# A change to a kernel

A Trainium2 kernel in raw Bass. Each change is traced through the code before it is run; then its result is given, and at the end why.

## The inputs

From the reference program:

~~~python
D_MODEL = 1024
BATCH = 1
SEQ = 512
DEPTH = 2
N_A_LAYERS = DEPTH // 2
N_B_LAYERS = DEPTH - N_A_LAYERS
D_FF = 2816
RMS_EPS = 1e-6
RWKV_HEAD_DIM = 64
RWKV_HEADS = D_MODEL // RWKV_HEAD_DIM
D_DECAY_LORA = 64
D_AAA_LORA = 64
D_MV_LORA = 32
D_GATE_LORA = 64
GN_EPS = 64e-5
DIL_GROUPS = ((128, 1), (512, 4), (2048, 16))
N_GROUPS = len(DIL_GROUPS)
ATTN_HEAD_DIM = 64
ATTN_HEADS = D_MODEL // ATTN_HEAD_DIM
Q_WIDTH = N_GROUPS * ATTN_HEADS * ATTN_HEAD_DIM
NEG_INF = -1e30
kernel_name = "rwkv7_yoco_dilated_macaron"
_drawn_inputs = setup_inputs
def setup_inputs(seed: int = 0) -> dict:
    key = jax.random.key(seed)
    ks = iter(jax.random.split(key, 40))
    f32 = jnp.float32
    D, F, NA, NB = D_MODEL, D_FF, N_A_LAYERS, N_B_LAYERS
    H, N = RWKV_HEADS, RWKV_HEAD_DIM
    def nrm(shape, scale):
        return jax.random.normal(next(ks), shape, f32) * scale
    def gain(shape):
        return 1.0 + nrm(shape, 0.02)
    def unif(shape, lo, hi):
        return jax.random.uniform(next(ks), shape, f32, lo, hi)
    return {
        "x": nrm((BATCH, SEQ, D), 1.0),
        "ffn_norm": gain((DEPTH, 2, D)),
        "ffn_w_in": nrm((DEPTH, 2, D, 2 * F), D ** -0.5),
        "ffn_w_out": nrm((DEPTH, 2, F, D), F ** -0.5),
        "mix_norm": gain((DEPTH, D)),
        "rwkv_mu": unif((NA, 6, D), 0.0, 1.0),
        "rwkv_w_rkv": nrm((NA, 3, D, D), D ** -0.5),
        "rwkv_w0": unif((NA, D), -5.0, -1.0),
        "rwkv_w1": nrm((NA, D, D_DECAY_LORA), D ** -0.5),
        "rwkv_w2": nrm((NA, D_DECAY_LORA, D), 0.1 * D_DECAY_LORA ** -0.5),
        "rwkv_a0": nrm((NA, D), 0.1),
        "rwkv_a1": nrm((NA, D, D_AAA_LORA), D ** -0.5),
        "rwkv_a2": nrm((NA, D_AAA_LORA, D), 0.5 * D_AAA_LORA ** -0.5),
        "rwkv_v0": 1.0 + nrm((NA - 1, D), 0.1),
        "rwkv_v1": nrm((NA - 1, D, D_MV_LORA), D ** -0.5),
        "rwkv_v2": nrm((NA - 1, D_MV_LORA, D), 0.5 * D_MV_LORA ** -0.5),
        "rwkv_g1": nrm((NA, D, D_GATE_LORA), D ** -0.5),
        "rwkv_g2": nrm((NA, D_GATE_LORA, D), D_GATE_LORA ** -0.5),
        "rwkv_k_k": 0.85 + nrm((NA, D), 0.05),
        "rwkv_k_a": 1.0 + nrm((NA, D), 0.05),
        "rwkv_r_k": nrm((NA, H, N), 0.1),
        "rwkv_ln_w": gain((NA, D)),
        "rwkv_ln_b": nrm((NA, D), 0.02),
        "rwkv_w_o": nrm((NA, D, D), D ** -0.5),
        "kv_norm": gain((D,)),
        "w_kv": nrm((D, 2 * Q_WIDTH), D ** -0.5),
        "k_norm": gain((N_GROUPS, ATTN_HEAD_DIM)),
        "attn_w_q": nrm((NB, D, Q_WIDTH), D ** -0.5),
        "q_norm": gain((NB, N_GROUPS, ATTN_HEAD_DIM)),
        "attn_w_o": nrm((NB, ATTN_HEADS * ATTN_HEAD_DIM, D), (ATTN_HEADS * ATTN_HEAD_DIM) ** -0.5),
    }
def setup_inputs(seed=0):
    import zlib
    import numpy as np
    out = dict(_drawn_inputs(seed))
    spreads = {}
    factors = {'ffn_norm': 3.323,
     'mix_norm': 2.884,
     'rwkv_w1': 8.0,
     'rwkv_w2': 8.0,
     'rwkv_k_k': 3.06,
     'rwkv_ln_w': 5.329,
     'rwkv_ln_b': 5.223,
     'kv_norm': 8.0,
     'k_norm': 8.0,
     'q_norm': 8.0}
    for name, (base, spread) in spreads.items():
        noise = np.random.default_rng([zlib.crc32(name.encode()), seed]).standard_normal(out[name].shape)
        drawn = base * np.exp(spread * noise) if base else spread * noise
        out[name] = __import__('jax').numpy.asarray(drawn.astype(out[name].dtype))
    for name, factor in factors.items():
        out[name] = (out[name] * factor).astype(out[name].dtype)
    return out
~~~

## The kernel

This version passes the check below. Parts that the changes do not touch are left out, as marked.

~~~python
from contextlib import ExitStack
import numpy as np
import concourse.bass as bass
from concourse import mybir
F32 = mybir.dt.float32
F32R = mybir.dt.float32r
ALU = mybir.AluOpType
ACT = mybir.ActivationFunctionType
AX = mybir.AxisListType
BF16 = mybir.dt.bfloat16
NEG = -1e30
P = 128
SLOTS = 4
LEAD = SLOTS - 1
CHUNK = 1024
KV_PHASE = 3
LEVELS = 6
ORDER = """
# ... lines 19 to 25 left out
    bs-1.0 state+0.1 lift+0.5 kk+2.0 inv-1.3 zs-2.5 decay-2.5 pend+0.0 ylo-1.0 gp-2.0 decay-2.6 zs-2.6
# ... lines 27 to 29 left out
EARLY = ("zwza", "tw", "ta", "dec", "undec", "pscan", "uscan", "pend", "tk", "kkp", "kk", "kka", "kp", "ara", "arr",
# ... lines 31 to 33 left out
def rwkv_steps(pairs, chunks):
    order = []
    for entry in ORDER.split():
        place, n = entry.split(".")
        at = max(place.find("+"), place.find("-"))
        order.append((place[:at], int(place[at:]), int(n)))
    steps = []
    for i in range(-3, pairs + 3):
        for kind, ahead, n in order:
# ... lines 43 to 45 left out
            elif q == pairs and kind in SPLIT_AT:
# ... lines 47 to 49 left out
    last = max(steps.index(("s", pairs - 1, chunks - 1)), steps.index(("gp", pairs - 2, 0)),
               steps.index(("ytp", pairs - 2, 0)))
# ... lines 52 to 56 left out
def build(nc, a, out, lo=0, upto=99):
    x_in = a["x"]
    _, T, D = x_in.shape
    KT = D // P
    FF = a["ffn_w_out"].shape[2]
    FT = FF // P
    TB = T // P
    EPS = 1e-6
    GROUPS = FT // 2
    G_CHUNKS = KT // 2
    FFN_CHUNKS = GROUPS * G_CHUNKS + FT
    assert T == 512 and D == 1024 and FT % 2 == 0 and GROUPS % 2 == 1 and (FT - 2) % SLOTS == 0
    ctx = ExitStack()
    with ctx:
        def sb(name, shape, dt=F32):
            return ctx.enter_context(nc.sbuf_tensor(name, shape, dt))
        def sem(name):
            return ctx.enter_context(nc.semaphore(name))
        GN_EPS = 64e-5
        psum = ctx.enter_context(nc.psum_tensor("bank", [P, 8, 512], F32))
        bank = [psum[:, i, :] for i in range(8)]
        def tensors(stack, **shapes):
            return [stack.enter_context(nc.sbuf_tensor(n, [P, *sh], dt)) for n, (sh, dt) in shapes.items()]
        CH, HD = 64, 64
        NC, UNITS = T // CH, 2 * TB
# ... lines 82 to 84 left out
        x, w_hi, ident, ones, par, stat, umask, lmask, ident2, head_ind = tensors(
            ctx, x=((KT, T), F32), w_hi=((SLOTS, CHUNK), F32R), ident=((P,), F32), ones=((P,), F32),
# ... lines 87 to 93 left out
        w_lo, square, ssq, rstd, diag = tensors(
            ctx, w_lo=((SLOTS, CHUNK), F32R), square=((2, T), F32), ssq=((T,), F32), rstd=((T,), F32),
            diag=((TB, P), F32))
        with ExitStack() as c:
            xg_hi, xg_lo, hid_hi, hid_lo, gate, up = tensors(
                c, xg_hi=((KT, T), F32R), xg_lo=((KT, T), F32R), hid_hi=((FT, T), F32R), hid_lo=((FT, T), F32R),
# ... lines 100 to 102 left out
        with ExitStack() as c:
# ... lines 104 to 107 left out
            with ExitStack() as c2:
                (tw, ta, dec, undec, resets, pcum, yt, ysq, ys, state, decayed, zs, cst, bs, units_k, ktok, inv_u, ln_w, bv,
                 _, ar, sel, ucum, kk, tk, pend) = tensors(
# ... lines 111 to 115 left out
                    sel=((KT, P), F32), ucum=((NC, CH + 1), F32), kk=((T,), F32), tk=((T,), F32), pend=((3, NC), F32))
# ... lines 117 to 122 left out
        NG = a["k_norm"].shape[0]
        HEADS = D // HD
        with ExitStack() as c:
# ... lines 126 to 130 left out
            with ExitStack() as c3:
                (spread_w,) = tensors(c3, spread_w=((2, 2, TB, 2, HD), F32))
# ... lines 133 to 156 left out
        for name in ("kv_norm", "rwkv_w0", "rwkv_a0", "rwkv_k_k", "rwkv_k_a", "rwkv_r_k", "rwkv_ln_w", "rwkv_ln_b"):
# ... lines 158 to 160 left out
            elif name != "kv_norm":
                v = v[0]
            vectors.append((name, v))
        for i, (name, _) in enumerate(vectors):
# ... lines 165 to 191 left out
        EVENTS = dict(
            exps=2, scan=4, kk=1, tk=1, kka=1, kp=1, ar=2, bk=2, pend=1, rk=1, bs=1,
# ... lines 194 to 205 left out
        id_zero = sem("id_zero")
        const_ready = sem("const_ready")
        w_landed = [[sem(f"w_landed{i}_{h}") for h in range(2)] for i in range(SLOTS)]
        w_hi_ready = sem("w_hi_ready")
        w_lo_ready = sem("w_lo_ready")
        w_used = sem("w_used")
        x_new = sem("x_new")
        sq_ready = sem("sq_ready")
        ssq_ready = sem("ssq_ready")
        xg_hi_ready = sem("xg_hi_ready")
        xg_lo_ready = sem("xg_lo_ready")
        ms_ready = sem("ms_ready")
        var_ready = sem("var_ready")
        inv_ready = sem("inv_ready")
        root_ready = sem("root_ready")
        diag_ready = sem("diag_ready")
        spread_done = sem("spread_done")
        rstd_ready = sem("rstd_ready")
        rstd_step = sem("rstd_step")
        squares_spread = sem("squares_spread")
        gate_scaled = sem("gate_scaled")
        up_scaled = sem("up_scaled")
        silu_done = sem("silu_done")
        hid_done = sem("hid_done")
        hid_hi_ready = sem("hid_hi_ready")
        hid_lo_ready = sem("hid_lo_ready")
        out_done = sem("out_done")
        y_turned = sem("y_turned")
        y_ready = sem("y_ready")
        y_right_ready = sem("y_right_ready")
        y_stored = sem("y_stored")
        stored = [sem(f"stored{i}") for i in range(2)]
        keys_landed = [[sem(f"keys_landed{i}_{g}") for g in range(3)] for i in range(2)]
        values_landed = [[sem(f"values_landed{i}_{g}") for g in range(3)] for i in range(2)]
        (staged_even, staged_odd, v_even, v_odd, group_normed, group_turned, group_squared, group_summed,
         group_inv, group_var, group_root, gains_ready, attn_mask_step, attn_const, negmax_ready,
         scores_done, p_ready, pv_done, converted, merged, exps_ready, weights_ready,
         w_spread, weighted, o_hi_ready, o_lo_ready, spread_source, picked_done) = [sem(n) for n in (
             "staged_even", "staged_odd", "v_even", "v_odd", "group_normed", "group_turned",
             "group_squared", "group_summed", "group_inv", "group_var", "group_root", "gains_ready", "attn_mask_step",
             "attn_const", "negmax_ready", "scores_done", "p_ready", "pv_done", "converted", "merged",
             "exps_ready", "weights_ready", "w_spread", "weighted", "o_hi_ready", "o_lo_ready", "spread_source", "picked_done")]
        u_copied = [sem(f"u_copied{f}") for f in range(2)]
        turn_done = [sem(f"turn_done{i}") for i in range(2)]
        turn_read = [sem(f"turn_read{i}") for i in range(2)]
        def plus(const, i, step):
            return const if i is None else i * step + const
        def load_chunk(sp, c, halves, i=None, step=0):
            s = c % SLOTS
            if i is not None or c >= SLOTS:
                sp.wait_ge(w_lo_ready, plus(c - SLOTS + 1, i, step))
            for h, (src, place) in enumerate(halves):
                sp.dma_start(place(w_raw[:, s, :]), src).then_inc(w_landed[s][h], 16)
# ... lines 259 to 261 left out
        def column_halves(srcs):
            return [(src, lambda slot, h=h: slot.rearrange("p (kt n) -> p kt n", kt=2)[:, :, h * 256:(h + 1) * 256])
                    for h, src in enumerate(srcs)]
        def split_hi(act, c, i=None, step=0):
            s = c % SLOTS
            for h in range(2):
                act.wait_ge(w_landed[s][h], plus((c // SLOTS + 1) * 16, i, step * 16 // SLOTS))
            if i is not None or c >= SLOTS:
                act.wait_ge(w_used, plus(c - SLOTS + 1, i, step))
            act.activation(w_hi[:, s, :], w_raw[:, s, :], ACT.Copy).then_inc(w_hi_ready, 1)
        def split_lo(pool, c, i=None, step=0):
            s = c % SLOTS
            pool.wait_ge(w_hi_ready, plus(c + 1, i, step))
            pool.tensor_tensor(w_lo[:, s, :], w_raw[:, s, :], w_hi[:, s, :].bitcast(F32),
# ... lines 276 to 292 left out
        def products(pe, o, s, w0, x_hi, x_lo, start, stop):
            hi, lo = w_hi[:, s, w0:w0 + P], w_lo[:, s, w0:w0 + P]
            pe.matmul(o, hi, x_hi, start=start, stop=False)
            pe.matmul(o, hi, x_lo, start=False, stop=False)
            return pe.matmul(o, lo, x_hi, start=False, stop=stop)
        def products_turned(pe, o, s, w0, x_hi, x_lo, start, stop):
            hi, lo = w_hi[:, s, w0:w0 + 512], w_lo[:, s, w0:w0 + 512]
# ... lines 300 to 302 left out
        def place(ph, m):
            return ph["order"].index(m)
        def update_dve(dve, ph):
            u, p, st = ph["update"], ph["prep"], ph["stat"]
            def new_x(i):
                m = ph["order"][i]
                if u == 0:
                    dve.wait_ge(x_turned, i + 1)
                    dve.tensor_copy(x[:, m], bank[m][:, :]).then_inc(x_new, 1)
                    return
                if i == KT - 1:
                    dve.wait_ge(w_used, ph["c0"])
                elif ph["order"] == IN_ORDER:
                    dve.wait_ge(out_done, ph["outs"] + i + 1)
                elif i == 3:
                    dve.wait_ge(w_used, ph["c0"] - G_CHUNKS)
                else:
                    dve.wait_ge(out_done, ph["outs"] + i + 1 - i // 4)
                dve.scalar_tensor_tensor(x[:, m], bank[m][:, :], ph["scale"], x[:, m],
                                         ALU.mult, ALU.add).then_inc(x_new, 1)
            def low(i):
                m = ph["order"][i]
                dve.wait_ge(xg_hi_ready, KT * p + i + 1)
                dve.scalar_tensor_tensor(xg_lo[:, m], x[:, m], col(ph["gain"], m), xg_hi[:, m].bitcast(F32),
# ... lines 327 to 334 left out
            first, ahead = (0, 4) if ph["order"] == IN_ORDER else (4, 2)
            if u is not None:
                for i in range(first):
# ... lines 338 to 341 left out
                if first:
                    low(first - 1)
                    add_squares(first - 1)
                for i in range(first, first + ahead):
# ... lines 346 to 348 left out
            for i in range(first, KT):
                if p is not None:
                    low(i)
                if u is not None and i + ahead < KT:
                    new_x(i + ahead)
                if ph["ssq"] is not None:
                    add_squares(i)
        def update_act(act, ph, first=0, end=KT):
            u, p, st = ph["x"], ph["prep"], ph["stat"]
            for i in range(first, end):
                m = ph["order"][i]
                act.wait_ge(x_new, KT * u + i + 1)
                if ph["update"] is None:
                    act.wait_ge(w_used, ph["c0"] - QKV_CHUNKS + m // 2 + 1)
                if p is not None:
                    act.activation(xg_hi[:, m], x[:, m], ACT.Copy, scale=col(ph["gain"], m)).then_inc(xg_hi_ready, 1)
                if st is not None:
# ... lines 366 to 370 left out
        def columns(ph):
            return TB if ph is mix0 else 2 * TB
        def mean_square_pe(pe, ph, b):
            if b == 0:
                pe.wait_ge(ssq_ready, KT * (ph["ssq"] + 1))
                pe.wait_ge(x_new, KT * (ph["x"] + 1))
            ts = slice(b * P, (b + 1) * P) if b < TB else slice(b - TB, T, TB)
# ... lines 378 to 380 left out
        def spread_squares_pe(pe, ph):
            pe.wait_ge(ssq_ready, KT * (ph["ssq"] + 1))
            pe.wait_ge(x_new, KT * (ph["x"] + 1))
            if ph["cols"] is not None:
                pe.wait_ge(var_ready, ph["cols"] + 1)
            pe.matmul(bank[7][:, :], ones[:, :], ssq[:, :], start=True, stop=True).then_inc(squares_spread, 1)
        def rstd_dve(dve, ph):
            n = ph["rstd"]
# ... lines 389 to 391 left out
            dve.tensor_scalar(rstd[:, :], bank[7][:, :], 1.0 / D, EPS, ALU.mult, ALU.add).then_inc(rstd_step, 1)
            dve.wait_ge(rstd_step, 2 * n + 1)
            dve.reciprocal(rstd[:, :], rstd[:, :]).then_inc(rstd_step, 1)
        def rstd_act(act, ph):
            act.wait_ge(rstd_step, 2 * (ph["rstd"] + 1))
            act.activation(rstd[:, :], rstd[:, :], ACT.Sqrt).then_inc(rstd_ready, 1)
# ... lines 398 to 402 left out
        def columns_dve(dve, ph):
# ... lines 404 to 410 left out
            if ph is not mix0:
# ... lines 412 to 420 left out
        PAIRS = GROUPS // 2
        IN_ORDER = tuple(range(KT))
        STEP = 2 * G_CHUNKS
        def peeled(ph):
            return int(ph["nth"] == 0)
        def ffn_load(sp, ph):
# ... lines 427 to 429 left out
            def group(c, g, i=None, js=range(G_CHUNKS)):
                for j in js:
                    load_chunk(sp, c + j, column_halves([
                        w_in[:, 2 * j:2 * j + 2, h, bass.ds(g * 256, 256)] for h in range(2)]), i, STEP)
# ... lines 434 to 437 left out
            if ph["update"] is None:
                for gi in range(len(KV_GROUPS) - 2, len(KV_GROUPS)):
                    store_group(sp, plan[KV_PHASE - lo], gi)
            with sp.Fori(0, PAIRS) as i:
                for u in range(2):
                    group(c0 + G_CHUNKS * (u + 1), i * 2 + (u + 1), i)
            c1 = c0 + GROUPS * G_CHUNKS
            load_chunk(sp, c1, row_halves(w_out[0:P, :]))
            with sp.Fori(0, (FT - 2) // SLOTS) as i:
                for u in range(SLOTS):
                    load_chunk(sp, c1 + 1 + u, row_halves(w_out[bass.ds(i * (SLOTS * P) + (1 + u) * P, P), :]), i, SLOTS)
            load_chunk(sp, c1 + FT - 1, row_halves(w_out[(FT - 1) * P:FT * P, :]))
        def ffn_act(act, ph):
            n, c0 = ph["n"], ph["c0"]
            base = ph["nth"] * FT
            def silus(t, i=None):
                for f in range(2):
                    act.wait_ge(gate_scaled, plus(base + t + f + 1, i, 4))
                    act.activation(gate[:, f], gate[:, f], ACT.Silu).then_inc(silu_done, 1)
                for f in range(2):
                    act.wait_ge(hid_done, plus(base + t + f + 1, i, 4))
                    act.activation(hid_hi[:, bass.ds(plus(t + f, i, 4), 1), :], up[:, f:f + 1, :],
                                   ACT.Copy).then_inc(hid_hi_ready, 1)
            if ph["update"] is None:
                for i in range(2):
                    act.wait_ge(stored[i], 16 * (len(KV_GROUPS) // 2))
            def two_groups(i=None):
                for u in range(2):
                    for j in range(G_CHUNKS):
                        split_hi(act, c0 + SLOTS + G_CHUNKS * u + j, i, STEP)
# ... lines 468 to 472 left out
            for j in range(G_CHUNKS - 1):
                split_hi(act, c0 + SLOTS + STEP * PAIRS + j)
            silus(FT - 2)
            c1 = c0 + LEAD + GROUPS * G_CHUNKS
            split_hi_run(act, c1, min(FT, CHUNKS - c1))
        def ffn_dve(dve, ph):
            n, c0 = ph["n"], ph["c0"]
            base = ph["nth"] * FT
            def evacuate(t, half, i=None):
                dve.wait_ge(w_used, plus(c0 + G_CHUNKS * (t // 2 + 1), i, STEP))
                for f in range(2):
                    dve.tensor_tensor(gate[:, f], bank[4 * half + f][:, :], rstd[:, :],
                                      ALU.mult).then_inc(gate_scaled, 1)
                for f in range(2):
                    if i is not None or base + t > 0:
                        dve.wait_ge(hid_lo_ready, plus(base + t, i, 4))
                    dve.tensor_tensor(up[:, f], bank[4 * half + 2 + f][:, :], rstd[:, :],
                                      ALU.mult).then_inc(up_scaled, 1)
                for f in range(2):
                    dve.wait_ge(silu_done, plus(base + t + f + 1, i, 4))
                    dve.wait_ge(up_scaled, plus(base + t + f + 1, i, 4))
                    dve.tensor_tensor(up[:, f], gate[:, f], up[:, f], ALU.mult).then_inc(hid_done, 1)
                for f in range(2):
                    dve.wait_ge(hid_hi_ready, plus(base + t + f + 1, i, 4))
                    tile = bass.ds(plus(t + f, i, 4), 1)
                    dve.tensor_tensor(hid_lo[:, tile, :], up[:, f:f + 1, :], hid_hi[:, tile, :].bitcast(F32),
                                      ALU.subtract).then_inc(hid_lo_ready, 1)
            dve.wait_ge(rstd_ready, ph["rstd"] + ph["copied"] + 1)
# ... lines 501 to 504 left out
                for u in range(2):
                    evacuate(2 * u, u, i)
            evacuate(FT - 2, 0)
        def ffn_pool(pool, ph):
            c = ph["c0"] + LEAD
            split_lo_run(pool, c, min(FFN_CHUNKS, CHUNKS - c))
        def ffn_pe(pe, ph):
            n, c0 = ph["n"], ph["c0"]
            base = ph["nth"] * FT
            if ph["update"] is None:
                pe.wait_ge(v_even, 2 * (KEYS_GROUPS - 1))
                pe.wait_ge(v_odd, 2 * (KEYS_GROUPS - 1))
            def group(c, g, half, i=None, first=False):
                for j in range(G_CHUNKS):
                    s = (c + j) % SLOTS
                    pe.wait_ge(w_lo_ready, plus(c + j + 1, i, STEP))
                    if j == 0 and g > 0 and (i is not None or base + g > 1):
                        pe.wait_ge(up_scaled, plus(base + 2 * (g - 1), i, 4))
                    for kk in range(2):
                        k = 2 * j + kk
                        if first:
                            pe.wait_ge(xg_lo_ready, KT * ph["prep"] + place(ph, k) + 1)
                        for m in range(4):
                            if first and k == 0:
                                pe.wait_ge(x_new, KT * ph["x"] + place(ph, m) + 1)
                            if half == 1 and k == 0 and m == 3:
                                pe.wait_ge(rstd_step, 2 * ph["rstd"] + 1)
                            last = products(pe, bank[4 * half + m][:, :], s, kk * 512 + m * P,
                                            xg_hi[:, k], xg_lo[:, k], k == 0, k == KT - 1)
                        if first and ph["stat"] is not None and j == 2 and kk == 0:
                            spread_squares_pe(pe, ph)
                    last.then_inc(w_used, 1)
            group(c0, 0, 0, first=True)
            if ph["update"] is None:
                pe.wait_ge(v_even, 2 * KEYS_GROUPS)
                pe.wait_ge(v_odd, 2 * KEYS_GROUPS)
            if peeled(ph):
                for u in range(2):
                    group(c0 + G_CHUNKS * (u + 1), u + 1, 1 - u)
            with pe.Fori(peeled(ph), PAIRS) as i:
                for u in range(2):
                    group(c0 + G_CHUNKS * (u + 1), u + 1, 1 - u, i)
            c1 = c0 + GROUPS * G_CHUNKS
            def rows(c, k, order, start=False, stop=False, i=None):
                s = c % SLOTS
                pe.wait_ge(w_lo_ready, plus(c + 1, i, SLOTS))
                tile = bass.ds(plus(k, i, SLOTS), 1)
                for m in order:
                    if start:
                        pe.wait_ge(up_scaled, base + FT - (2 if m >= 4 else 0))
                        pe.wait_ge(hid_lo_ready, base + FT - 2)
                    last = products(pe, bank[m][:, :], s, m * P, hid_hi[:, tile, :], hid_lo[:, tile, :],
                                    start, stop)
                    if stop and m < KT - 1:
                        last.then_inc(out_done, 1)
                last.then_inc(w_used, 1)
            rows(c1, 0, [4, 5, 6, 7, 0, 1, 2, 3], start=True)
            with pe.Fori(0, (FT - 2) // SLOTS) as i:
                for u in range(SLOTS):
                    if u == SLOTS - 1:
                        pe.wait_ge(hid_lo_ready, base + FT)
                    rows(c1 + 1 + u, 1 + u, range(KT), i=i)
            rows(c1 + FT - 1, FT - 1, range(KT), stop=True)
        def start_load(sp, load_chunks):
            for b in range(TB):
                sp.dma_start(x_rows[:, b, :], x_in[0, b * P:(b + 1) * P, :]).then_inc(x_landed[b], 16)
            load_chunks(range(1))
            for first, n, v in PAR_LOADS:
                sp.dma_start(par_rows[first % P:first % P + n * KT, first // P, :],
                             v.rearrange("(k p) -> k p", p=P)).then_inc(par_landed, 16)
            for i, v in enumerate((a["k_norm"], a["q_norm"][0])):
                row = PAR_QK - P + i * NG
                for half in range(2):
                    sp.dma_start(par_rows[row:row + NG, 1, half * HD:(half + 1) * HD], v).then_inc(par_landed, 16)
            load_chunks(range(1, G_CHUNKS))
        def start_pool(pool):
            pool.memset(ident[:, :], 0.0).then_inc(id_zero, 1)
            pool.wait_ge(id_zero, 1)
            pool.affine_select(out=ident[:, :], in_=ident[:, :], compare_op=ALU.not_equal, fill=1.0, base=0,
                               pattern=[[-1, P]], channel_multiplier=1).then_inc(const_ready, 1)
            pool.memset(ones[:, :], 1.0).then_inc(const_ready, 1)
        def start_pe(pe):
# ... lines 587 to 594 left out
            pe.wait_ge(x_new, 2)
# ... lines 596 to 605 left out
        HD = 64
        PAIRS_H = D // P
        CH = 64
        NC = T // CH
# ... lines 610 to 642 left out
        def mix_hi_act(act, n, c0):
            s = n % RING
            act.wait_ge(mix_ready, n + 1)
            if n >= RING:
                act.wait_ge(w_used, c0 + n - RING + 1)
# ... lines 648 to 653 left out
        def lora_places(own):
            return ((MIX_W, lora_wa[:, 1 - own, :, 0:HD]), (MIX_A, lora_wa[:, 1 - own, :, HD:P]),
                    (MIX_G, lora_g[:, :, (1 - own) * HD:(2 - own) * HD]))
        def scale_lora_dve(dve):
            dve.wait_ge(lora_landed, 16 * 3)
            for _, own in lora_places(1):
                gain = par[:, PAR["mix0"]:PAR["mix0"] + KT]
                dve.tensor_tensor(own, own, gain.unsqueeze(2).to_broadcast([P, KT, HD]), ALU.mult).then_inc(rwkv_const, 1)
            dve.wait_ge(rwkv_const, 6 + 3)
            for (j, own), (_, shifted) in zip(lora_places(1), lora_places(0)):
                mu = par[:, PAR[f"mu{j}"]:PAR[f"mu{j}"] + KT]
                dve.tensor_tensor(shifted, own, mu.unsqueeze(2).to_broadcast([P, KT, HD]), ALU.mult
# ... lines 666 to 669 left out
        def before_rwkv_dve(dve, ph):
# ... lines 671 to 681 left out
            dve.wait_ge(w_used, ph["c0"] - FT)
# ... lines 683 to 686 left out
        def rwkv_load(sp, ph):
# ... lines 688 to 690 left out
            sp.wait_ge(w_used, c0 - FT)
            for (_, own), name in zip(lora_places(1), ("rwkv_w1", "rwkv_a1", "rwkv_g1")):
                sp.dma_start(own, a[name][0].rearrange("(k p) n -> p k n", p=P)).then_inc(lora_landed, 16)
            sp.wait_ge(x_new, KT * (ph["x"] + 1))
            sp.dma_start(lora2[0:HD, 0], a["rwkv_w2"][0]).then_inc(lora_landed, 16)
            sp.dma_start(lora2[HD:P, 0], a["rwkv_a2"][0]).then_inc(lora_landed, 16)
            sp.dma_start(lora2[HD:P, 1], a["rwkv_g2"][0]).then_inc(lora_landed, 16)
            for i, w in enumerate([1, 0, 2]):
                for k in range(0 if i else LEAD, KT):
                    load_chunk(sp, c0 + i * KT + k, row_halves(a["rwkv_w_rkv"][0, w, k * P:(k + 1) * P, :]))
            sp.wait_ge(w_used, c0 + 3 * KT)
            for hh in range(2):
                src = a["rwkv_ln_w"][0].rearrange("(q h d) -> h q d", h=2, d=HD)[hh].unsqueeze(0)
                sp.dma_start(ln_w[head(1 - hh)], src.to_broadcast([CH, KT, HD])).then_inc(lora_landed, 16)
# ... lines 705 to 707 left out
        inorms_padded = lora_u[0:HD, 1, :]
# ... lines 709 to 722 left out
        def rwkv_project_act(act, ph):
# ... lines 724 to 727 left out
            act.activation(rstd[:, :], bank[5][:, :], ACT.Copy).then_inc(rstd_ready, 1)
            mix_act(act, 0, c0)
            for t in range(MIX_TILES):
                if t + 1 < RING:
                    mix_act(act, t + 1, c0)
                elif t >= RING:
# ... lines 734 to 758 left out
        def value_halves(m, odd):
            rows = slice(odd * CH, (odd + 1) * CH)
            src = bank[m][rows, :].rearrange("p (q h d) -> p q h d", h=2, d=HD)
            res = []
            for hh in range(2):
                dst = slice((1 - hh) * CH, (2 - hh) * CH)
                res.append((v2[dst, m % 2 * 4:m % 2 * 4 + 4, 2 * (m // 2) + odd, :], src[:, :, hh, :]))
            return res
        def copy_values_act(act, c0):
            for m in range(8):
                if m < 7:
                    act.wait_ge(projected, 14 + m + 1)
                else:
                    act.wait_ge(w_used, c0 + 3 * KT)
                for dst, src in value_halves(m, 0):
                    act.activation(dst, src, ACT.Copy).then_inc(v_even_copied, 1)
        def copy_values_dve(dve, c0):
            for m in range(8):
                if m < 7:
                    dve.wait_ge(projected, 14 + m + 1)
                else:
                    dve.wait_ge(w_used, c0 + 3 * KT)
                for dst, src in value_halves(m, 1):
                    dve.tensor_copy(dst, src).then_inc(v_odd_copied, 1)
        def lora_act(act):
            act.wait_ge(lora_added, 1)
            act.activation(lora_u[0:HD, 0], lora_u[0:HD, 0], ACT.Tanh).then_inc(lora_ready, 1)
            act.wait_ge(lora_scaled, 3)
            act.activation(lora_u[HD:P, 1], k_sq[0:HD, 1], ACT.Copy).then_inc(lora_ready, 1)
            act.wait_ge(lora_added, 2)
            act.activation(lora_u[HD:P, 1], lora_u[HD:P, 1], ACT.Sigmoid).then_inc(lora_ready, 1)
        def lora_scale_dve(dve):
            for n, (dst, b) in enumerate(((lora_u[:, 0], 0), (k_sq[:, 0], 2), (k_sq[:, 1], 1))):
                dve.wait_ge(lora_summed, (1, 3, 2)[n])
                dve.tensor_tensor(dst, bank[b][:, :], rstd[:, :], ALU.mult).then_inc(lora_scaled, 1)
            dve.wait_ge(lora_scaled, 2)
            dve.tensor_tensor(lora_u[:, 0, 1:T], lora_u[:, 0, 1:T], k_sq[:, 0, 0:T - 1], ALU.add).then_inc(lora_added, 1)
        def lora_gate_dve(dve):
            dve.wait_ge(lora_ready, 2)
            dve.tensor_tensor(lora_u[HD:P, 1, 1:T], k_sq[HD:P, 1, 0:T - 1], lora_u[HD:P, 1, 1:T],
                              ALU.add).then_inc(lora_added, 1)
        def copy_projection(act, i, c0):
            for m in range(8):
                if m < 7:
                    act.wait_ge(projected, 7 * i + m + 1)
                else:
                    act.wait_ge(w_used, c0 + KT * (i + 1))
                act.activation((k_all, r_all)[i][:, m], bank[m][:, :], ACT.Copy).then_inc(projection_copied, 1)
        def rwkv_project_dve(dve, ph):
            dve.wait_ge(rwkv_const, RWKV_CONSTS)
            dve.wait_ge(spread_done, 1)
            for k in range(KT + 2):
                if k == 0:
                    dve.wait_ge(rstd_ready, 1 + 1)
                if k < KT:
                    dve.scalar_tensor_tensor(h[:, k, 1:T + 1], x[:, k], col(ph["h_gain"], k), rstd[:, :],
# ... lines 815 to 827 left out
            for n in range(RING, MIX_TILES):
                mix_dve(dve, n)
                mix_lo_dve(dve, n)
                if n == 2 * KT + LEAD:
                    for half in range(2):
                        pscan_dve(dve, 0, half)
                    dve.wait_ge(norm_summed, 1)
                    for half in range(2):
                        uscan_dve(dve, 0, half)
# ... lines 837 to 842 left out
        def rwkv_project_pe(pe, ph):
            c0 = ph["c0"]
            pe.wait_ge(rwkv_const, RWKV_CONSTS)
            for k in range(KT):
                for n, (b, w) in enumerate(((0, lora_wa[:, 0, k]), (1, lora_g[:, k]), (2, lora_wa[:, 1, k]))):
                    pe.wait_ge(x_new, KT * ph["x"] + (n if k == 0 else k) + 1)
# ... lines 849 to 856 left out
            def row(i, k, ms):
# ... lines 858 to 861 left out
                for m in ms:
# ... lines 863 to 865 left out
                    elif k == 0:
                        pe.wait_ge(projection_copied, 8 * (i - 1) + m + 1)
                    if i < 2:
                        last = products(pe, bank[m][:, :], s, m * P, mix_hi[:, slot], mix_lo[:, slot], k == 0, k == KT - 1)
# ... lines 870 to 876 left out
            for i in range(2):
                for k in range(KT):
                    row(i, k, FIRST_BANKS if i == k == 0 else range(8)).then_inc(w_used, 1)
# ... lines 880 to 890 left out
            after_read(pe, 0, "kk")
            for k in range(3):
                row(2, k, (0,)).then_inc(w_used, 1)
            for k in range(3, KT):
                row(2, k, range(8)).then_inc(w_used, 1)
        steps = rwkv_steps(PAIRS_H, NC)
        WORK = dict(zwza=["zw", "za"], kkp=["kk"], bsp=["bs"], un=["ub", "uk"], tu=["btok", "ktok"], ba=["ba0", "ba1"],
                    flip=["flip"], ytp=["yt"], gp=["gate"])
        work_order = [(0, "zw"), (0, "za"), (0, "kk")]
        for kind, q, n in steps:
            work_order += [(q, f"{w}{n}" if kind in ("un", "flip") else w) for w in WORK.get(kind, [])]
        work_at = {w: i for i, w in enumerate(work_order)}
# ... lines 903 to 906 left out
        for i, w in enumerate(work_order):
# ... lines 908 to 914 left out
        READS = dict(act=dict(tw=["zw"], ta=["za"], bs=["bs"], btok=["btok"], ktok=["ktok"], baa=["ba0"], ys=["yt"],
                              inv=["flip"]),
                     dve=dict(kk=["kk"], amb=["ub"], amk=["uk"], bad=["ba1"], yg=["gate"]))
        read_at = {(0, "zw"): ("act", 1), (0, "za"): ("act", 2), (0, "kk"): ("dve", 1)}
# ... lines 919 to 940 left out
        def need(eng, name, q, n=None):
            per = EVENTS[name]
            if q >= 0 and per * q + (per if n is None else n) > 0:
                eng.wait_ge(S[name], per * q + (per if n is None else n))
        def done(ins, name):
            ins.then_inc(S[name], 1)
        def head(hh):
            return slice(hh * CH, (hh + 1) * CH)
# ... lines 949 to 966 left out
        def zwza_pe(pe, q, _):
            work_free(pe, q, "zw")
            work_free(pe, q, "za")
            pe.matmul(work_bank(q, "zw")[:, :], lora2[0:HD, 0, q * P:(q + 1) * P], lora_u[0:HD, 0],
                      start=True, stop=True).then_inc(work_done, 1)
            pe.matmul(work_bank(q, "za")[:, :], lora2[HD:P, 0, q * P:(q + 1) * P], lora_u[HD:P, 0],
# ... lines 973 to 989 left out
        def half_scan(dve, out, factors, n):
            part = slice(n * NC // 2, (n + 1) * NC // 2)
            done(dve.tensor_tensor_scan(flat(out[:, part, :]), flat(factors[:, part, :]), flat(resets[:, part, :]),
# ... lines 993 to 1011 left out
        def kkp_pe(pe, q, _):
# ... lines 1013 to 1015 left out
            work_free(pe, q, "kk")
            pe.matmul(work_bank(q, "kk")[:, :], sel[0:HD, q, :], inorms_padded,
                      start=True, stop=True).then_inc(work_done, 1)
        def kk_dve(dve, q, _):
            work_full(dve, q, "kk")
            need(dve, "kka", q - 1)
            need(dve, "ar", q - 1, 1)
            ins = dve.scalar_tensor_tensor(kk[:, :], k_all[:, q], col("rwkv_k_k", q), work_bank(q, "kk")[:, :],
                                           ALU.mult, ALU.mult)
            read_work(ins, q, "kk")
        def kka_dve(dve, q, _):
            after_read(dve, q, "kk")
            after_read(dve, q, "za")
            need(dve, "tk", q)
            done(dve.scalar_tensor_tensor(ta[:, :], ta[:, :], 1.0, kk[:, :], ALU.add, ALU.mult), "kka")
        def kp_pool(pool, q, _):
            need(pool, "tk", q)
            after_read(pool, q, "kk")
            done(pool.tensor_tensor(k_all[:, q], k_all[:, q], tk[:, :], ALU.mult), "kp")
        def ara_dve(dve, q, _):
            need(dve, "scan", q, 2)
            after_read(dve, q, "kk")
            need(dve, "y", q - 3)
            done(dve.scalar_tensor_tensor(ar[:, 2 - q % 3, :, 0, :], pcum[:, :, 0:CH], -2.0, chunks(kk[:, :]),
# ... lines 1040 to 1068 left out
        def un_pe(pe, q, n):
# ... lines 1070 to 1073 left out
            for c in range(4 * n, 4 * n + 4):
                for hh in range(2):
                    for which, w in enumerate(("ub", "uk")):
# ... lines 1077 to 1417 left out
        def pool_masks(pool):
# ... lines 1419 to 1426 left out
            for i in range(2):
                chain(pool.affine_select(out=umask[:, i], in_=umask[:, i], compare_op=ALU.is_ge if i else ALU.is_gt, fill=0.0,
                                         base=0, pattern=[[1, P]], channel_multiplier=-1))
# ... lines 1430 to 1448 left out
        def pool_select(pool, ph):
            pool.wait_ge(norm_summed, 1)
            pool.memset(sel[0:HD, :, :], 0.0).then_inc(sel_ready, 1)
            pool.wait_ge(sel_ready, 2)
            m = sel[0:HD, :, :].rearrange("p q (h d) -> p q h d", h=2)
            pool.affine_select(out=m, in_=m, compare_op=ALU.not_equal, fill=0.5, base=0,
                               pattern=[[-2, KT], [-1, 2], [0, HD]], channel_multiplier=1).then_inc(sel_ready, 1)
# ... lines 1456 to 1464 left out
        def rwkv_dve(dve, ph):
            rwkv_project_dve(dve, ph)
            copy_values_dve(dve, ph["c0"])
            dve.wait_ge(w_used, ph["c0"] + 3 * KT)
# ... lines 1469 to 1491 left out
        def rwkv_pe(pe, ph):
# ... lines 1493 to 1497 left out
            def wo_rows(k, ms):
                pe.wait_ge(w_lo_ready, c0 + k + 1)
                need(pe, "y_lo", k)
                for m in ms:
# ... lines 1502 to 1507 left out
                    if k == KT - 1 and m < KT - 1:
                        last.then_inc(out_done, 1)
# ... lines 1510 to 1519 left out
            for k in range(SLOTS):
                wo_rows(k, late).then_inc(w_used, 1)
            for k in range(SLOTS, KT):
                wo_rows(k, range(KT)).then_inc(w_used, 1)
        COLS = 512
# ... lines 1525 to 1537 left out
        def qkv_source(kind, g, hf, j):
            w, first = (a["attn_w_q"][0], 0) if kind == "q" else (a["w_kv"], 0 if kind == "k" else NG * D)
            first += g * D + hf * COLS
            return [(w[(2 * j + kk) * P:(2 * j + kk + 1) * P, first:first + COLS],
                     lambda slot, kk=kk: slot[:, kk * COLS:(kk + 1) * COLS]) for kk in range(2)]
# ... lines 1543 to 1570 left out
        def regroup_act(act, ph, gi, j):
            if gi != first_regrouped(ph) - 1:
                return
            act.wait_ge(w_used, ph["c0"] + gi * QKV_CHUNKS + j + 1)
# ... lines 1575 to 1577 left out
        def regroup_dve(dve, ph, gi):
            if gi != first_regrouped(ph) - 1:
                return
            for k in range(KT):
                dve.wait_ge(xg_hi_ready, KT * ph["prep2"] + k + 1)
                dve.scalar_tensor_tensor(regrouped(xg_lo[:, k]), strided(x[:, k]), col(ph["gain"], k),
                                         regrouped(xg_hi[:, k].bitcast(F32)), ALU.mult, ALU.subtract).then_inc(xg_lo_ready, 1)
# ... lines 1585 to 1601 left out
        def qkv_pe(pe, ph):
            for gi, grp in enumerate(ph["groups"]):
                for j in range(QKV_CHUNKS):
                    c = ph["c0"] + gi * QKV_CHUNKS + j
                    pe.wait_ge(w_lo_ready, c + 1)
                    for kk in range(2):
# ... lines 1608 to 1612 left out
                        for b in range(TB):
                            if k == 0:
                                if gi == 0:
                                    pe.wait_ge(x_new, KT * ph["x"] + b + 1)
                                banks_free(pe, ph, gi, b)
                                if gi == 1 and b == TB - 1:
                                    pe.wait_ge(var_ready, ph["cols"] + 1)
                                    if ph["groups"] is KV_GROUPS:
                                        pe.wait_ge(rstd_step, 2 * ph["rstd"] + 1)
# ... lines 1622 to 1626 left out
                    last.then_inc(w_used, 1)
# ... lines 1628 to 1638 left out
        def qkv_act(act, ph):
            act.wait_ge(root_ready, ph["cols"] + 1)
            for gi, (kind, g, hf) in enumerate(ph["groups"]):
# ... lines 1642 to 1651 left out
                act.wait_ge(w_used, end)
# ... lines 1653 to 1684 left out
        def qkv_dve(dve, ph):
# ... lines 1686 to 1690 left out
            for gi, (kind, g, hf) in enumerate(ph["groups"]):
# ... lines 1692 to 1695 left out
                if kind == "v":
                    dve.wait_ge(w_used, end)
# ... lines 1698 to 1738 left out
        def qkv_pool(pool, ph):
# ... lines 1740 to 1745 left out
            pool.wait_ge(x_new, KT * (ph["x"] + 1))
# ... lines 1747 to 1754 left out
        UNITS_A = [(q, f, half) for q in range(PAIRS_H) for f in range(2) for half in range(2)]
# ... lines 1756 to 1796 left out
        def attn_load(sp, ph):
# ... lines 1798 to 1800 left out
            sp.wait_ge(w_used, ph["c0"] + len(Q_GROUPS) * QKV_CHUNKS)
# ... lines 1802 to 1810 left out
        def load_wo(sp, ph, j):
            k, first = j % SLOTS * 2, 0 if j >= SLOTS else COLS
            load_chunk(sp, ph["c0"] + len(Q_GROUPS) * QKV_CHUNKS + j, [
                (a["attn_w_o"][0, (k + kk) * P:(k + kk + 1) * P, first:first + COLS],
                 lambda slot, kk=kk: slot[:, kk * COLS:(kk + 1) * COLS]) for kk in range(2)])
        def score_bank(i, hh):
            return bank[2 * (i % 2) + hh]
        def scores_pe(pe, i):
            q, f, half = UNITS_A[i]
# ... lines 1820 to 1850 left out
        def pv_pe(pe, i):
            q, f, half = UNITS_A[i]
# ... lines 1853 to 1928 left out
        def attn_pe(pe, ph):
# ... lines 1930 to 1948 left out
            def wo_row(j, kk, k, m0):
                pe.wait_ge(w_lo_ready, c0 + j + 1)
                for m in range(m0, m0 + 4):
                    last = products(pe, bank[m][:, :], (c0 + j) % SLOTS, kk * COLS + m % 4 * P,
                                    o_hl[:, k, 0], o_hl[:, k, 1], k == 0, k == KT - 1)
                    if k == KT - 1 and m % 4 != 3:
                        last.then_inc(out_done, 1)
                if kk == 1:
                    last.then_inc(w_used, 1)
# ... lines 1958 to 1971 left out
        def exps_act(act, i):
            q, f, half = UNITS_A[i]
# ... lines 1974 to 1983 left out
        def attn_act(act, ph):
# ... lines 1985 to 1997 left out
            def spread(q):
# ... lines 1999 to 2002 left out
                for f in range(2):
                    act.activation(spread_w[:, q % 2, f], joint[:, 1 + f, :, 2 * q:2 * q + 2].unsqueeze(3).to_broadcast(
                        [P, TB, 2, HD]), ACT.Copy).then_inc(spread_source, 1)
# ... lines 2006 to 2022 left out
        def negmax_dve(dve, i):
            q, f, half = UNITS_A[i]
# ... lines 2025 to 2029 left out
        def attn_dve(dve, ph):
            qkv_dve(dve, ph)
            for i in range(1, NU + 2):
# ... lines 2033 to 2040 left out
                if i >= 2:
                    q, f, half = UNITS_A[i - 2]
# ... lines 2043 to 2080 left out
        def end_pe(pe, ph):
            for m in range(KT):
                pe.wait_ge(x_new, KT * ph["x"] + m + 1)
# ... lines 2084 to 2119 left out
        c, u, p, st, ssqs, cols, rstds, outs, ffns, before = 0, 0, 0, 0, 0, 0, 0, 0, 0, None
        for ph in plan:
# ... lines 2122 to 2214 left out
~~~

## The check

Each version is built for the chip and then run in the instruction-level simulator with its race detector on. The run must end, and the outputs must be finite and agree with the reference within bounds. A version can fail by a data race, a semaphore race, a deadlock, NaN or inf, wrong values, a read of memory that it has not written, or a refusal by the build. The simulator fills memory that was never written with NaN and refuses most reads of bytes that still belong to an earlier tile. The race detector takes semaphore waits and drains, with what follows from them, as order. Queue order serves between TensorE's matmuls and transposes, except in the row-tile case below; on another engine it does not order a compute instruction's write after an earlier compute instruction's read, whatever the distance. It also counts as data races, when nothing orders them, two engines on one PSUM bank and 32-partition quadrant, reads included; two matmuls from different row tiles of one tiling mode into one bank and quadrant; and two Pool instructions in which different Q7 cores both read or both write the same 16 partitions, the cores being counted from each operand's start partition. A wait on an engine's compute instruction covers its earlier compute instructions. Most reads of SBUF or PSUM bytes last written under another tensor's name are refused, padding included.

## Change 1, to the kernel above

~~~diff
--- before.py
+++ after.py
@@ -549,15 +549,22 @@
                 s = c % SLOTS
                 pe.wait_ge(w_lo_ready, plus(c + 1, i, SLOTS))
                 tile = bass.ds(plus(k, i, SLOTS), 1)
-                for m in order:
+                order = list(order)
+                for i_m, upper in enumerate(order):
+                    lower = order[(i_m + KT // 2) % KT]
                     if start:
-                        pe.wait_ge(up_scaled, base + FT - (2 if m >= 4 else 0))
+                        for m in (upper, lower):
+                            pe.wait_ge(up_scaled, base + FT - (2 if m >= 4 else 0))
                         pe.wait_ge(hid_lo_ready, base + FT - 2)
-                    last = products(pe, bank[m][:, :], s, m * P, hid_hi[:, tile, :], hid_lo[:, tile, :],
-                                    start, stop)
-                    if stop and m < KT - 1:
-                        last.then_inc(out_done, 1)
-                last.then_inc(w_used, 1)
+                    for w, h in ((w_hi, hid_hi), (w_hi, hid_lo), (w_lo, hid_hi)):
+                        for half, m in ((slice(0, HD), upper), (slice(HD, P), lower)):
+                            last = pe.matmul(bank[m][:, :], w[half, s, m * P:(m + 1) * P], h[half, tile, :],
+                                             start=start and i_m < KT // 2 and w is w_hi and h is hid_hi,
+                                             stop=stop and i_m >= KT // 2 and w is w_lo, skip_group_check=True)
+                            if stop and i_m >= KT // 2 and w is w_lo and m < KT - 1:
+                                last.then_inc(out_done, 1)
+                            elif w is w_lo and i_m == KT - 1 and half.start == HD:
+                                last.then_inc(w_used, 1)
             rows(c1, 0, [4, 5, 6, 7, 0, 1, 2, 3], start=True)
             with pe.Fori(0, (FT - 2) // SLOTS) as i:
                 for u in range(SLOTS):
~~~

### Trace

1. The diff has one region, `rows` in `ffn_pe`.
 - `order = list(order)` and the `enumerate` loop give two banks per trip, `upper` and `lower = order[(i_m + KT // 2) % KT]`, with KT = 8.
 - The start waits on `up_scaled` are repeated for both banks; the `hid_lo_ready` wait stays.
 - `products` (three matmuls with K=128) becomes six matmuls with K=64, on partitions 0:64 into bank `upper` and 64:128 into bank `lower`. Operands are `w_hi`, `w_lo`, `hid_hi`, `hid_lo`.
 - `start` is set for `i_m < 4` on the hi·hi product, `stop` for `i_m >= 4` on the w_lo product.
 - `out_done` and `w_used` increments move under an `if`/`elif`.

2. Trips by hand for the first row, `rows(c1, 0, [4, 5, 6, 7, 0, 1, 2, 3], start=True)`:
 - i_m=0: upper 4, lower 0. i_m=1: 5, 1. i_m=2: 6, 2. i_m=3: 7, 3.
 - i_m=4: upper 0, lower 4. i_m=5: 1, 5. i_m=6: 2, 6. i_m=7: 3, 7.
 
 Each bank receives rows 0:64 once and rows 64:128 once, so the contraction is complete. All three products are covered: hi·hi, hi·lo, lo·hi.

3. Do the start flags lose a partial sum? On i_m=0..3 the hi·hi matmul starts banks 4,0,5,1,6,2,7,3, once each. On i_m=4..7 `start` is False, so the second half accumulates. No bank is started twice. The Trainium skill says a first_mm matmul clears bits over its own bank and quadrants only, so a start in bank 0 leaves bank 4 alone. Arithmetic in issue order is sound.

4. Operand legality. `w[half, s, m*P:(m+1)*P]` is 64 partitions by 128 columns; `h[half, tile, :]` is 64 partitions by one tile of 512. Both operands start at partition 0 or both at 64, legal row-tile positions by the skill's tiling section. Output is 128 partitions by 512 fp32, one bank. `HD` is 64, defined in `build`. No new bytes are read: whole tiles were already written by ScalarE, Pool and DVE under the same names. Nothing here suggests a refusal.

5. The start waits. For pair (4, 0) the code waits `up_scaled >= base + FT - 2` and then `>= base + FT`. The evacuation of the last group, `evacuate(FT - 2, 0)`, increments `up_scaled` without needing this row, because its `w_used` wait concerns the earlier group chunks. The stronger wait only delays the first matmul. No cycle comes from it.

6. Are the two writers of one bank ordered? In row 0, bank 0 is written at i_m=0 by the tile on partitions 64:128, then at i_m=4 by the tile on partitions 0:64. Both use the same 64-row mode and cover all four PSUM quadrants. Between them on TensorE stand the other matmuls of i_m=0 and those of i_m=1..3.

7. What could close that gap? The PE waits between them are on `up_scaled` and `hid_lo_ready`, met by DVE instructions. At i_m=4 they name values already observed at i_m=0. DVE's increments there do not follow from the row's own bank 0 matmuls: no semaphore is incremented by this row until its end. A wait on `w_lo_ready` occurs once, at the top. So only queue order stands between the two. The check states that queue order does not serve across row tiles, and counts two matmuls from different row tiles into one bank and quadrant as a data race. The PSUM page of the Trainium skill says likewise that software must synchronise different row tiles on one bank. Matmuls completing in program order is also stated there for TensorE, but it does not remove this stated exception. The distance of four trips is no ordering edge.

8. A middle row, `range(KT)`: i_m=0 is banks 0, 4; i_m=4 is 4, 0. Bank 0 again has partitions 0:64 then 64:128, with no wait between. The same pattern holds in every row, within the row.

9. The increments in the last row, `stop=True`. Formerly banks 0..6 incremented `out_done` in that order. Now i_m=4 increments for bank 4, then bank 0; i_m=5 for 5, then 1; i_m=6 for 6, then 2; i_m=7 has upper 7 (no increment) and lower 3. The total is still seven.

10. The consumer is `dve.wait_ge(out_done, ph["outs"] + i + 1)` with `m = i` in the in-order case. For i=0 it is met by bank 4's last matmul; bank 0's last matmul is issued after that one. DVE may then read bank 0 while TensorE writes it. At i=1 the second count is bank 0's, yet bank 1 finishes only at the fourth. Values and bank order both fail for low banks. Which phases use `IN_ORDER` is in left-out plan lines, but the other branch's first count is also 1.

11. Does `w_used` keep its count? In rows with `stop=False`, i_m=7, half 64:128, w_lo reaches the `elif` and increments once. In the last row the same matmul has m=3: `stop and i_m >= KT // 2 and w is w_lo and m < KT - 1` is true, so it increments `out_done` and the `elif` is skipped. Bank 7's matmul has `half.start` 0 and fails the `elif`. The last row therefore never increments `w_used`.

12. Consequence: w_used ends at c0 − 1 of the next phase. For i = KT − 1 DVE waits `w_used >= ph["c0"]` before the last `x_new`. In the RWKV phase PE's loop waits on `x_new` up to KT·x + 8 before its weight rows, whose `w_used` increments come later. Neither advances: a deadlock, reached only after all FFN rows have run.

13. Weighing. Three faults: the row-tile pair on one bank in the very first `rows` call, present on every schedule; the early `out_done` read at the end of the FFN; the missing `w_used` count, which stops the run later still. The first two are data races and are met before the stall. The forecast is a data race on PSUM banks, with the deadlock as the alternative should the stall be reported ahead of it.

Verdict before the run: it fails with a data race (chance of passing: 2 in 100).

### Result

The version was refused by the build.

~~~text
AssertionError: matmul with a register-addressed operand needs every operand at partition 0; lhsT starts at partition 64
  line 2202, in build: @block.tensor
  line 2206, in _: ph.get("pe", nothing)(pe, ph)
  line 573, in ffn_pe: rows(c1 + 1 + u, 1 + u, range(KT), i=i)
  line 561, in rows: last = pe.matmul(bank[m][:, :], w[half, s, m * P:(m + 1) * P], h[half, tile, :],
~~~

## Trying a fix

The build objects to `lhsT` at partition 64 beside a register-addressed operand. Line 573 calls `rows` inside `pe.Fori`, so `plus(k, i, SLOTS)` makes `tile` a register address, and the change's `slice(HD, P)` starts both operands at 64; step 4 overlooked this. The first `rows` call has constant addresses and was built. Unrolling the five trips keeps the split in every row, which widening the loop's matmuls would not. Steps 6 to 11 also hold: both row tiles enter one bank unordered, `out_done` counts banks out of order, and the last row drops `w_used`. The repair tried here has completion waits in mid row and between rows, banks finishing 0 to 7, and one `w_used` per row. Adjacent bank pairs, swapped in a second pass, supply that finishing order.

~~~diff
--- before.py
+++ after.py
@@ -231,4 +231,5 @@
         hid_lo_ready = sem("hid_lo_ready")
         out_done = sem("out_done")
+        half_summed = sem("half_summed")
         y_turned = sem("y_turned")
         y_ready = sem("y_ready")
@@ -550,22 +551,25 @@
                 pe.wait_ge(w_lo_ready, plus(c + 1, i, SLOTS))
                 tile = bass.ds(plus(k, i, SLOTS), 1)
+                pe.wait_ge(w_used, plus(c, i, SLOTS))
                 order = list(order)
-                for i_m, upper in enumerate(order):
-                    lower = order[(i_m + KT // 2) % KT]
-                    if start:
-                        for m in (upper, lower):
-                            pe.wait_ge(up_scaled, base + FT - (2 if m >= 4 else 0))
-                        pe.wait_ge(hid_lo_ready, base + FT - 2)
-                    for w, h in ((w_hi, hid_hi), (w_hi, hid_lo), (w_lo, hid_hi)):
-                        for half, m in ((slice(0, HD), upper), (slice(HD, P), lower)):
-                            last = pe.matmul(bank[m][:, :], w[half, s, m * P:(m + 1) * P], h[half, tile, :],
-                                             start=start and i_m < KT // 2 and w is w_hi and h is hid_hi,
-                                             stop=stop and i_m >= KT // 2 and w is w_lo, skip_group_check=True)
-                            if stop and i_m >= KT // 2 and w is w_lo and m < KT - 1:
-                                last.then_inc(out_done, 1)
-                            elif w is w_lo and i_m == KT - 1 and half.start == HD:
-                                last.then_inc(w_used, 1)
+                for turn in range(2):
+                    if turn == 1:
+                        pe.wait_ge(half_summed, plus(base + k + 1, i, SLOTS))
+                    for pair in zip(order[::2], order[1::2]):
+                        if start and turn == 0:
+                            for m in pair:
+                                pe.wait_ge(up_scaled, base + FT - (2 if m >= 4 else 0))
+                            pe.wait_ge(hid_lo_ready, base + FT - 2)
+                        for w, h in ((w_hi, hid_hi), (w_hi, hid_lo), (w_lo, hid_hi)):
+                            for side, m in zip((turn, 1 - turn), pair):
+                                half = slice(side * HD, (side + 1) * HD)
+                                last = pe.matmul(bank[m][:, :], w[half, s, m * P:(m + 1) * P], h[half, tile, :],
+                                                 start=start and turn == 0 and w is w_hi and h is hid_hi,
+                                                 stop=stop and turn == 1 and w is w_lo, skip_group_check=True)
+                                if stop and turn == 1 and w is w_lo and m < KT - 1:
+                                    last.then_inc(out_done, 1)
+                    last.then_inc(w_used if turn == 1 else half_summed, 1)
             rows(c1, 0, [4, 5, 6, 7, 0, 1, 2, 3], start=True)
-            with pe.Fori(0, (FT - 2) // SLOTS) as i:
+            for i in range((FT - 2) // SLOTS):
                 for u in range(SLOTS):
                     if u == SLOTS - 1:
~~~

Python integers make `tile` a fixed address in every row. Within a pass the two row tiles touch different banks; `half_summed` at `base + k + 1` orders the passes, and `w_used` at the row's chunk number orders the rows. The last row gives seven `out_done` counts for banks 0 to 6, then `w_used` after bank 7. Risks are one more semaphore, a longer TensorE program and left-out rules for 64-row matmuls; none looks likely to bite. Chance of passing: 77 in 100.

The patched version passed the check.

The run confirms that the build accepts `rows` once its trips are unrolled, and that the version as a whole is correct in the simulator; it was not run on a chip. It does not test the waits or the pairing alone. The patch cures the fault and keeps the split in every row. It gives up the hardware loop and overlap across pass and row boundaries, and its `w_used` wait before the first row seems more order than needed.

## Why change 1 failed

The deciding rule comes from the build's message: a matmul with a register-addressed operand needs every operand at partition 0. In the passing kernel `products` protected these lines, since its operands span all 128 partitions from 0 even in the loop. A second rule lies behind it, from the check and the PSUM page of the Trainium skill: two matmuls from different row tiles of one tiling mode that write one bank and quadrant need a completion wait or an explicit drain between them, whatever their distance in the queue.

On a chip. The build refuses this version, so no program exists and nothing reaches a chip.

The trace in hindsight. Step 4 went wrong. It treated `h[half, tile, :]` as "one tile of 512", judged partition 64 by row-tile positions alone, and ended "Nothing here suggests a refusal." It never joined `tile = bass.ds(plus(k, i, SLOTS), 1)` to the `Fori` call with `i=i`. Step 8 took up a middle row but asked only about bank order, so step 13 left the refusal out of its faults and wrongly forecast a data race. The printed code showed a loop variable in one operand and a start of 64 in both; the rule itself stands in the message.

The row-tile race of steps 6 to 8, the early `out_done` of step 10 and the lost `w_used` of step 11 follow from the printed lines; the use of `IN_ORDER` after an FFN, on which part of step 10 rests, and the phase order and chunk numbers that step 12 uses are in left-out plan lines. No run showed these faults, because the build stopped first. The patched version has none of them: waits on `half_summed` and `w_used` stand between the two row tiles' visits to a bank, banks finish from 0 to 7, and every row increments `w_used` once.

To carry over. When a matmul's operands are moved off partition 0, as in a split into row tiles, check whether any operand's address is held in a register, as with a `Fori` loop variable; if one is, the builder's message requires every operand to start at partition 0.
